# A change to a kernel

A Trainium2 kernel in raw Bass for eight cores. Each change is traced through the code before it is run; then its result is given, and at the end why.

## The inputs

From the reference program:

~~~python
D_MODEL = 1024
BATCH = 1
SEQ = 2048
DEPTH = 1
MIX_WIDTH = D_MODEL
HGRN_WIDTH = D_MODEL // 2
HGRN_EXPAND = 128
HGRN_HEADS = HGRN_WIDTH // HGRN_EXPAND
HGRN_DV = HGRN_WIDTH // HGRN_HEADS
HGRN_CHUNK = 64
FOX_WIDTH = MIX_WIDTH - HGRN_WIDTH
FOX_HEAD_DIM = 64
FOX_HEADS = FOX_WIDTH // FOX_HEAD_DIM
Q_BLOCK = 128
D_FF = 4 * D_MODEL
NORM_EPS = 1e-6
SPLIT_SIZES = (HGRN_WIDTH, HGRN_WIDTH, HGRN_WIDTH, HGRN_WIDTH,
               FOX_WIDTH, FOX_WIDTH, FOX_WIDTH, FOX_HEADS)
IN_COLS = sum(SPLIT_SIZES)
SPLIT_POINTS = tuple(int(v) for v in np.cumsum(SPLIT_SIZES)[:-1])
kernel_name = "hymba_hgrn2_fox_hybrid"
_drawn_inputs = setup_inputs
def setup_inputs(seed: int = 0) -> dict:
    key = jax.random.key(seed)
    ks = jax.random.split(key, 12)
    f32 = jnp.float32
    x = jax.random.normal(ks[0], (BATCH, SEQ, D_MODEL), f32)
    lower_bounds = 0.1 * jax.random.normal(ks[1], (DEPTH, HGRN_WIDTH), f32)
    norm1_w = 1.0 + 0.02 * jax.random.normal(ks[2], (DEPTH, D_MODEL), f32)
    w_in = jax.random.normal(ks[3], (DEPTH, D_MODEL, IN_COLS), f32) * D_MODEL ** -0.5
    fox_f_bias = jax.random.uniform(ks[4], (DEPTH, FOX_HEADS), f32, minval=0.0, maxval=3.0)
    q_norm_w = 1.0 + 0.02 * jax.random.normal(ks[5], (DEPTH, FOX_HEAD_DIM), f32)
    k_norm_w = 1.0 + 0.02 * jax.random.normal(ks[6], (DEPTH, FOX_HEAD_DIM), f32)
    hgrn_norm_w = 1.0 + 0.02 * jax.random.normal(ks[7], (DEPTH, HGRN_DV), f32)
    w_out = jax.random.normal(ks[8], (DEPTH, MIX_WIDTH, D_MODEL), f32) * MIX_WIDTH ** -0.5
    norm2_w = 1.0 + 0.02 * jax.random.normal(ks[9], (DEPTH, D_MODEL), f32)
    w_up = jax.random.normal(ks[10], (DEPTH, D_MODEL, D_FF), f32) * D_MODEL ** -0.5
    w_down = jax.random.normal(ks[11], (DEPTH, D_FF, D_MODEL), f32) * D_FF ** -0.5
    return {"x": x, "lower_bounds": lower_bounds, "norm1_w": norm1_w, "w_in": w_in,
            "fox_f_bias": fox_f_bias, "q_norm_w": q_norm_w, "k_norm_w": k_norm_w,
            "hgrn_norm_w": hgrn_norm_w, "w_out": w_out, "norm2_w": norm2_w,
            "w_up": w_up, "w_down": w_down}
def setup_inputs(seed=0):
    import zlib
    import numpy as np
    out = dict(_drawn_inputs(seed))
    spreads = {}
    factors = {'q_norm_w': 8.0, 'k_norm_w': 8.0, 'hgrn_norm_w': 6.681, 'norm2_w': 3.372}
    for name, (base, spread) in spreads.items():
        noise = np.random.default_rng([zlib.crc32(name.encode()), seed]).standard_normal(out[name].shape)
        drawn = base * np.exp(spread * noise) if base else spread * noise
        out[name] = __import__('jax').numpy.asarray(drawn.astype(out[name].dtype))
    for name, factor in factors.items():
        out[name] = (out[name] * factor).astype(out[name].dtype)
    return out
~~~

## The kernel

This version passes the check below. Parts that the changes do not touch are left out, as marked.

~~~python
from contextlib import ExitStack
import concourse.bass as bass
from concourse import mybir
F32 = mybir.dt.float32
F32R = mybir.dt.float32r
ALU = mybir.AluOpType
ACT = mybir.ActivationFunctionType
AX = mybir.AxisListType
CORES = 8
P = 128
BANK = 512
S = 2048
DM = 1024
DT = DM // P
TT = S // P
OWN = TT // CORES
EARLIER = TT - OWN
HH = 4
FH = 8
FD = 64
# ... lines 21 to 25 left out
LV = 7
LATE = 204 * 1024
HQ, HG, FQ, HF0, FK, FV, HI, HF, OUT0, OUT1 = range(10)
# ... lines 29 to 35 left out
PAIRS = DT // 2
POOL_PAIR = PAIRS - 2
SLOT = [g % 2 if g <= HF else (g + 1) % 2 if g <= OUT1 else (2, 1, 0)[(g - UP[0]) % 3] for g in range(GROUPS)]
BEFORE = [max((b for b in range(g) if SLOT[b] == SLOT[g]), default=None) for g in range(GROUPS)]
LAST = TT - 2
JOBS = [(g, n) for g in (HQ, HG, FQ, HF0, FK, FV) for n in range(OWN)] + [(g, n) for n in range(OWN, LAST) for g in (FK, FV)]
JOBS += [(g, n) for g in (FK, FV) for n in range(LAST, TT)] + [(HI, n) for n in range(OWN)]
TURNS = OWN
# ... lines 44 to 49 stand in the diff
PIECES = len(ROWS)
BOTH = PARTS
ROW_AT = [0, S - (BETWEEN + 1) * P]
SMALL = {"lb": BANK, "qk_w": 2 * FD, "hgrn_w": P, "f_bias": FH, "ff": DT * FH, "pad": FH * TT}
SMALL_AT = {name: sum(list(SMALL.values())[:i]) for i, name in enumerate(SMALL)}
# ... lines 55 to 79 left out
class Shared:
    def __init__(self, nc, ctx):
        def sb(name, shape, dt=F32):
            return ctx.enter_context(nc.sbuf_tensor(name, shape, dt))
        def sem(name):
            return ctx.enter_context(nc.semaphore(name))
# ... lines 86 to 94 left out
        self.ff = self.packed("ff").rearrange("p (d h) -> p d h", d=DT)
        self.pad = self.packed("pad")
        self.raw = sb("raw", [P, PAIRS, 2, BANK])
        self.w_hi = [sb(f"w_hi{k}", [P, DT, BANK], F32R) for k in range(2)]
        self.w_lo = [sb(f"w_lo{k}", [P, DT, BANK], F32R) for k in range(2)]
        self.rstd = sb("rstd", [P, TT])
# ... lines 101 to 104 left out
        self.banks = ctx.enter_context(nc.psum_tensor("banks", [P, 8, BANK], F32))
# ... lines 106 to 110 left out
        self.turn_stored, self.v_stored = ([sem(f"{n}_stored{k}") for k in range(2)] for n in ("turn", "v"))
    def packed(self, name):
        return self.small[:, SMALL_AT[name]:SMALL_AT[name] + SMALL[name]]
    def wait_used(self, eng, g):
# ... lines 115 to 118 left out
        elif g == HI:
            eng.wait_ge(self.i_ready, EARLIER)
# ... lines 121 to 129 left out
    def wait_lo(self, eng, g, k):
        if k == POOL_PAIR:
            eng.wait_ge(self.lo_pool, g + 1)
        else:
            eng.wait_ge(self.lo_dve, (PAIRS - 1) * g + (k if k < POOL_PAIR else k - 1) + 1)
def load_group(sp, c, weights, g, pairs=range(PAIRS)):
    for k in pairs:
        if g >= 1:
            c.wait_lo(sp, g - 1, k)
        sp.dma_start(c.raw[:, k], weights[SAME.get(g, g), :, 2 * k:2 * k + 2, :]).then_inc(c.raw_in[k], 16)
def cut_hi(nc, act, c, g, pairs=range(PAIRS)):
    for k in pairs:
        act.wait_ge(c.raw_in[k], 16 * (g + 1))
        if k == pairs[0] and BEFORE[g] is not None:
            c.wait_used(act, BEFORE[g])
        nc.scalar.copy(c.w_hi[SLOT[g]][:, 2 * k:2 * k + 2, :], c.raw[:, k]).then_inc(c.w_hi_done, 1)
def cut_lo(ops, c, g, k, done):
    ops.tensor_tensor(c.w_lo[SLOT[g]][:, 2 * k:2 * k + 2, :], c.raw[:, k], c.w_hi[SLOT[g]][:, 2 * k:2 * k + 2, :].bitcast(F32),
                      ALU.subtract).then_inc(done, 1)
def cut_lo_pool(nc, pool, c, g):
    pool.wait_ge(c.w_hi_done, PAIRS * g + POOL_PAIR + 1)
    cut_lo(nc.gpsimd, c, g, POOL_PAIR, c.lo_pool)
def cut_lo_dve(nc, dve, c, g, pairs=range(PAIRS)):
    for k in pairs:
        if k != POOL_PAIR:
            dve.wait_ge(c.w_hi_done, PAIRS * g + k + 1)
            cut_lo(nc.vector, c, g, k, c.lo_dve)
class Tiles:
    HALVES = (slice(0, DT // 2), slice(DT // 2, DT))
    ALL = slice(0, DT)
    def __init__(self, nc, ctx, arena, x):
        def sem(name):
            return ctx.enter_context(nc.semaphore("x_" + name))
        self.nc, self.x = nc, x
# ... lines 164 to 187 stand in the diff
    def cut_hi(self, act, c, m, half=None):
        ds, count = self.part(m, half)
        act.wait_ge(self.scaled_done, count)
        if 2 <= m < TT + 2:
            act.wait_ge(c.acc_ready, JOB[(FV, m - 2)] + 1)
        elif TT + 2 <= m < SECOND + 2:
            act.wait_ge(c.acc_ready, JOB[(HI, m - 2 - TT)] + 1)
        elif m >= SECOND + 2:
            act.wait_ge(c.i_ready, m - 2 - SECOND + 1)
        self.nc.scalar.copy(self.hi[:, m % 2, ds], self.raw[:, m % 2, ds]).then_inc(self.hi_done, 1)
    def cut_lo(self, dve, m, half=None):
        ds, count = self.part(m, half)
        dve.wait_ge(self.hi_done, count)
        self.nc.vector.tensor_tensor(self.lo[:, m % 2, ds], self.raw[:, m % 2, ds], self.hi[:, m % 2, ds].bitcast(F32),
                                     ALU.subtract).then_inc(self.lo_done, 1)
# ... lines 203 to 209 stand in the diff
                last = three_pass(self.nc, out, x_hi, x_lo, w_hi, w_lo, d == 0, d == DT - 1)
                continue
            if d % 2 == 0:
                pe.wait_ge(c.w_hi_done, PAIRS * g + d // 2 + 1)
            self.nc.tensor.matmul(out, x_hi, w_hi, start=d == 0, stop=False)
            self.nc.tensor.matmul(out, x_lo, w_hi, start=False, stop=False)
            if d % 2 == 1:
                c.wait_lo(pe, g, d // 2)
                for e in (d - 1, d):
                    last = self.nc.tensor.matmul(out, self.hi[:, m % 2, e, :], c.w_lo[SLOT[g]][:, e, :], start=False,
                                                 stop=e == DT - 1)
        return last
class WithinOwn:
    WIDTH = OWN * P
    FIRST, SECOND = range(4), range(4, LV + 1)
    def __init__(self, nc, c, ctx, arena, level_ps, small_ps, kdt):
        def sem(name):
            return ctx.enter_context(nc.semaphore("r_" + name))
# ... lines 228 to 236 left out
        (self.mask_step, self.blank, self.kept, self.turned, self.turn_out, self.lnf_done, self.b_done, self.eb_done, self.d_done, self.e_done,
         self.ql_done, self.k_done, self.kl_done, self.decay_done, self.a_ready, self.masked_done, self.a_done, self.kdt_ready,
         self.kdt_done, self.kv_ready, self.kv_done) = (sem(n) for n in (
# ... lines 240 to 277 left out
    def copy_turned(self, act, j):
        act.wait_ge(self.turned, j + 1)
        dst = (self.q, self.f)[j // OWN][:, :, OWN - 1 - j % OWN, :]
# ... lines 281 to 318 left out
    def dve_queries(self, dve, h, levels):
        for lvl in levels:
            if lvl < LV:
                dve.wait_ge(self.e_done, 8 * h + lvl + 1)
                dst, src, by = (self.halves(ap, lvl)[:, :, 1, :] for ap in (self.ql[:, lvl, :], self.flat(self.q, h), self.e[:, lvl, :]))
            else:
                dve.wait_ge(self.eb_done, h + 1)
                self.nc.vector.tensor_copy(self.c.decay[:, h:h + 1], self.eb[:, P - 1:P]).then_inc(self.decay_done, 1)
                dst, src, by = self.c.q_decayed[:, h, :], self.flat(self.q, h), self.eb[:]
# ... lines 328 to 340 left out
    def pool_keys(self, pool, h, levels):
        pool.wait_ge(self.k_done, h + 1)
        for lvl in levels:
            pool.wait_ge(self.e_done, 8 * h + lvl + 1)
            if lvl < LV:
                pool.wait_ge(self.a_ready, OWN * h)
                dst, src, by = (self.halves(ap, lvl)[:, :, 0, :] for ap in (self.kl[:, lvl, :], self.k[:], self.e[:, lvl, :]))
            else:
                pool.wait_ge(self.kdt_ready, h)
                dst, src, by = self.kd[:], self.k[:], self.e[:, LV, :]
            self.nc.gpsimd.tensor_tensor(dst, src, by, ALU.mult).then_inc(self.kl_done, 1)
# ... lines 352 to 368 left out
class HeadKeys:
# ... lines 370 to 373 left out
    def load_queries(self, sp, h):
        pair, dims = h // 2, slice(h % 2 * FD, (h % 2 + 1) * FD)
        src = self.q_in.rearrange("(part pair) p t -> pair p part t", part=2)[pair][dims]
        for half in range(2):
            sp.dma_start(self.q[half * FD:(half + 1) * FD].bitcast(F32), src).then_inc(self.q_loaded, 16)
    def load(self, sp, h, cols=slice(0, S)):
        pair, dims = h // 2, slice(h % 2 * FD, (h % 2 + 1) * FD)
        for part in range(2):
            sp.dma_start(self.kst[part * FD:(part + 1) * FD, cols].bitcast(F32),
                         self.k_in[part * FH // 2 + pair][dims, cols]).then_inc(self.kst_loaded, 16)
def first_pass(nc, c, ctx, block, tiles, arena, head_keys, inp, q_out, k_out, v_out, cum_out):
    def sb(name, shape, dt=F32):
        return arena.put("p_" + name, shape, dt)
    def sem(name):
        return ctx.enter_context(nc.semaphore("p_" + name))
    level_ps, small_ps = c.banks[:, 5:7].rearrange("p b (l t) -> p (b l) t", t=P), c.banks[:, 7]
    kdt = arena.late("p_kdt", [P, HH, P])
# ... lines 391 to 397 stand in the diff
    gate2 = sb("gate2", [P, 2, 2 * FH])
    gate, soft, sums_in, sums_ex = (sb(n, [P, FH, TT]) for n in ("gate", "soft", "sums_in", "sums_ex"))
    keep = sb("keep", [P, FH, TT])
    cb = sb("cb", [P, P])
    v_stage, cb_t = sb("v_stage", [P, 2, BANK]), sb("cb_t", [P, P])
    work, sig, normed, turned, qss, qrs = (arena.late("p_" + n, shape, dt) for n, shape, dt in (
        ("work", [P, BANK], F32), ("sig", [P, BANK], F32), ("normed", [P, 2, BANK], F32), ("turned", [P, 2, FH, P], F32R),
        ("qss", [P, FH], F32), ("qrs", [P, FH], F32)))
    ff_hi, ff_ready, lb_step, lb_act = (sem(n) for n in ("ff_hi", "ff_ready", "lb_step", "lb_act"))
    x_tok_in, x_squared, ss_step, rstd_done = (sem(n) for n in ("x_tok_in", "x_squared", "ss_step", "rstd_done"))
    squared, sig_done, f_sig, f_step, weighed, head_sums, head_rstd, normed_done, turn_hi = (sem(n) for n in (
        "squared_heads", "sig_done", "f_sig", "f_step", "weighed", "head_sums", "head_rstd", "normed_done", "turn_hi"))
    turn_ready, turn_out, g_step, gate_ready, gate_copied, gate_turned, gate_read, gate_split = (sem(n) for n in (
        "turn_ready", "turn_out", "g_step", "gate_ready", "gate_copied", "gate_turned", "gate_read", "gate_split"))
    gl_dve, gl_act, gl_pe = (sem(n) for n in ("gl_dve", "gl_act", "gl_pe"))
# ... lines 413 to 416 left out
    def part_of(n):
        h, part = divmod(n - OWN, 3)
        return (h, part) if h < HH else (None, None)
    @block.sync
    def _(sp):
# ... lines 422 to 426 left out
        def load_tokens(n):
            sp.wait_ge(x_squared, n)
            sp.dma_start(x_tok[:], inp["x_tok"][n]).then_inc(x_tok_in, 16)
        def store_v(n):
# ... lines 431 to 449 stand in the diff
        load_group(sp, c, inp["weights"], FK)
        load_group(sp, c, inp["weights"], FV)
        for r in range(TURNS):
            store_turn(r)
        tiles.load(sp, OWN + 1)
# ... lines 455 to 464 left out
        tiles.load(sp, TT)
        store_turn(TURNS + LAST - 1)
        tiles.load(sp, TT + 1)
        sp.wait_ge(within.a_done, OWN * HH)
        for k in range(2):
# ... lines 470 to 479 stand in the diff
        store_v(TT - 1)
        tiles.load(sp, SECOND)
        tiles.load(sp, SECOND + 1)
    @block.gpsimd
    def _(pool):
        def constants():
# ... lines 486 to 491 left out
            nc.gpsimd.memset(c.eps_fd[:], FD * EPS).then_inc(made, 1)
# ... lines 493 to 504 left out
        def token_rstd(n):
            pool.wait_ge(x_squared, n + 1)
            nc.gpsimd.tensor_tensor(ss[:, n:n + 1], ss[:, n:n + 1], c.eps_dm[:], ALU.add).then_inc(ss_step, 1)
            pool.wait_ge(ss_step, n + 1)
            nc.gpsimd.tensor_tensor(c.rstd[:, n:n + 1], ss[:, n:n + 1], c.neg_half[:, 0:1], ALU.pow).then_inc(rstd_done, 1)
        def rstd_of_heads(g, n):
# ... lines 511 to 513 left out
            nc.gpsimd.tensor_tensor(qrs[:], qss[:], c.eps_fd[:], ALU.add).then_inc(head_rstd, 1)
            pool.wait_ge(head_rstd, 3 * i + 1)
            nc.gpsimd.tensor_tensor(qrs[:], qrs[:], c.neg_half[:], ALU.pow).then_inc(head_rstd, 1)
            pool.wait_ge(head_rstd, 3 * i + 2)
            nc.gpsimd.tensor_tensor(qrs[:], qrs[:], c.rstd[:, n:n + 1].broadcast_to([P, FH]), ALU.mult).then_inc(head_rstd, 1)
        constants()
        cut_lo_pool(nc, pool, c, HQ)
        token_rstd(0)
        cut_lo_pool(nc, pool, c, HG)
        token_rstd(1)
        for g in (FQ, HF0):
            cut_lo_pool(nc, pool, c, g)
        for n in range(OWN):
            rstd_of_heads(FQ, n)
        for g in (FK, FV):
            cut_lo_pool(nc, pool, c, g)
        within.blank_keys(pool)
        for n in range(OWN):
            rstd_of_heads(FK, n)
        token_rstd(OWN)
        for n in range(OWN, TT):
            h, part = part_of(n)
# ... lines 536 to 545 left out
    def _(act):
        def square_x(n):
            act.wait_ge(x_tok_in, 16 * (n + 1))
            nc.scalar.activation(x_tok[:], x_tok[:], ACT.Square, accum_out=ss[:, n:n + 1]).then_inc(x_squared, 1)
        def square_heads(g, n):
# ... lines 551 to 557 stand in the diff
                act.wait_ge(c.turn_stored[r % 2], 16 * (r // 2))
            nc.scalar.copy(turned[:, r % 2, 0:PAIRS].rearrange("p g t -> p (g t)"), turn_ps[:, r % 2]).then_inc(turn_hi, 1)
# ... lines 560 to 566 stand in the diff
            act.wait_ge(gl_act, 1)
            nc.scalar.activation(soft[:], soft[:], ACT.Exp, scale=-1.0).then_inc(gl_act, 1)
# ... lines 569 to 601 stand in the diff
        for n in range(OWN):
            square_heads(FK, n)
            within.copy_turned(act, n)
        copy_turn(TURNS)
        within.copy_turned(act, OWN)
        tiles.cut_hi(act, c, OWN)
        within.copy_turned(act, OWN + 1)
        within.act_logs(act, 0)
        for n in range(OWN, TT):
            h, part = part_of(n)
            if n + 1 < TT:
                square_x(n + 1)
                tiles.cut_hi(act, c, n + 1)
            if part == 0:
                within.act_exponents(act, h, within.FIRST)
            elif part == 1:
# ... lines 618 to 637 stand in the diff
        def bank(g, n):
# ... lines 639 to 645 stand in the diff
        def output_gate(n):
            src = bank(HG, n)
            dve.wait_ge(sig_done, n + 1)
            nc.vector.scalar_tensor_tensor(c.g_own[:, n], src, c.rstd[:, n:n + 1], sig[:], ALU.mult, ALU.mult).then_inc(c.acc_free, 1)
            dve.wait_ge(c.acc_free, JOB[(HG, n)] + 1)
            by_head = c.g_own[:, n].rearrange("p (h e) -> p h e", h=HH)
            nc.vector.tensor_tensor(by_head, by_head, c.hgrn_w[:].unsqueeze(1).broadcast_to([P, HH, P]), ALU.mult).then_inc(g_step, 1)
        def forget(n):
            dst = within.f_tok[:, n]
            dve.wait_ge(f_sig, n + 1)
            nc.vector.tensor_tensor(dst, dst, c.one_less[:], ALU.mult).then_inc(c.acc_free, 1)
            dve.wait_ge(c.acc_free, JOB[(HF0, n)] + 1)
            nc.vector.tensor_tensor(dst, dst, c.lb[:], ALU.add).then_inc(f_step, 1)
        def inputs(n):
            nc.vector.tensor_scalar(c.v_own[:, n], bank(HI, n), c.rstd[:, n:n + 1], None, ALU.mult).then_inc(c.acc_free, 1)
        def weigh_heads(g, n):
            i, w = norm_index(g, n), int(g == FK)
            src = bank(g, n)
            dve.wait_ge(squared, i + 1)
            if i >= 2:
                dve.wait_ge(turn_ready, i - 1)
            nc.vector.tensor_tensor(heads(normed[:, i % 2]), heads(src), c.qk_w[:, w:w + 1, :].broadcast_to([P, FH, FD]),
                                    ALU.mult).then_inc(c.acc_free, 1)
            dve.wait_ge(head_rstd, 3 * i)
            nc.vector.tensor_reduce(qss[:], heads(work[:]), AX.X, ALU.add).then_inc(head_sums, 1)
        def norm_heads(g, n):
            i = norm_index(g, n)
            dve.wait_ge(c.acc_free, JOB[(g, n)] + 1)
# ... lines 674 to 676 left out
        def low_turn(r):
            dve.wait_ge(turn_hi, r + 1)
            high, low = (turned[:, r % 2, k * PAIRS:(k + 1) * PAIRS].rearrange("p g t -> p (g t)") for k in range(2))
            nc.vector.tensor_tensor(low, turn_ps[:, r % 2], high.bitcast(F32), ALU.subtract).then_inc(turn_out, 1)
        def value(n):
            src = bank(FV, n)
            if n >= 2:
                dve.wait_ge(c.v_stored[n % 2], 16 * (n // 2))
            nc.vector.tensor_scalar(v_stage[:, n % 2], src, c.rstd[:, n:n + 1], None, ALU.mult).then_inc(c.acc_free, 1)
        def gate_copy(n):
            dve.wait_ge(gate_ready, n + 1)
            if n >= 2:
                dve.wait_ge(gate_turned, n - 1)
            nc.vector.tensor_copy(gate_t[:, n % 2, :], misc[0:2 * FH, P:2 * P]).then_inc(gate_copied, 1)
        def gate_logits(n):
# ... lines 692 to 695 left out
            nc.vector.tensor_scalar(gate2[:, n % 2], misc[:, 2 * P:2 * P + 2 * FH], c.rstd[:, n:n + 1], None, ALU.mult).then_inc(gate_read, 1)
# ... lines 697 to 711 left out
        def gate_padded():
            dve.wait_ge(gl_pe, 1)
            nc.vector.tensor_tensor(cb[:], c.pad, misc[:, 0:P], ALU.subtract).then_inc(gl_dve, 1)
        def lower_bounds():
            dve.wait_ge(lb_act, 1)
            nc.vector.reciprocal(c.lb[:], c.one_less[:]).then_inc(lb_step, 1)
        def lower_bounds_left():
            dve.wait_ge(lb_step, 2)
            nc.vector.tensor_tensor(c.one_less[:], c.one_less[:], c.lb[:], ALU.mult).then_inc(lb_step, 1)
            dve.wait_ge(lb_step, 3)
            nc.vector.tensor_tensor(c.lb[:], c.one_less[:], c.one_less[:], ALU.subtract).then_inc(lb_step, 1)
            dve.wait_ge(lb_step, 4)
            nc.vector.tensor_scalar(c.one_less[:], c.lb[:], -1.0, 1.0, ALU.mult, ALU.add).then_inc(lb_step, 1)
            dve.wait_ge(lb_step, 5)
# ... lines 726 to 749 stand in the diff
        nc.vector.tensor_scalar(c.hgrn_w[:], c.hgrn_w[:], float(P) ** 0.5, None, ALU.mult).then_inc(c.dve_made, 1)
# ... lines 751 to 760 stand in the diff
        weigh_heads(FQ, 1)
        cut_lo_dve(nc, dve, c, FK, (0, 1))
        norm_heads(FQ, 1)
# ... lines 764 to 774 stand in the diff
        tiles.scale(dve, OWN)
        gate_logits(0)
        weigh_heads(FK, 0)
        norm_heads(FK, 0)
        gate_copy(1)
        weigh_heads(FK, 1)
        norm_heads(FK, 1)
        gate_logits(1)
        value(0)
        tiles.cut_lo(dve, OWN)
        low_turn(TURNS)
# ... lines 786 to 792 stand in the diff
            if part in (0, 1):
                within.dve_differences(dve, h, (within.FIRST, within.SECOND)[part])
            if n + 1 < TT:
                tiles.cut_lo(dve, n + 1)
            gate_logits(n)
# ... lines 798 to 826 stand in the diff
        within.dve_states(dve)
    @block.tensor
# ... lines 829 to 842 stand in the diff
                m = nc.tensor.matmul(misc[0:FH, P:2 * P], ff_cat[:, d, 0:FH], tiles.lo[:, n % 2, d, :], start=False, stop=d == DT - 1)
            m.then_inc(gate_ready, 1)
        def turn_gates(n):
            pe.wait_ge(gate_copied, n + 1)
            nc.tensor.transpose(misc[:, 2 * P:2 * P + 2 * FH], gate_t[:, n % 2, :], c.ident[0:2 * FH, 0:2 * FH]).then_inc(gate_turned, 1)
        def turn(r):
            pe.wait_ge(normed_done, r + 1)
            if r >= 2:
                pe.wait_ge(turn_out, r - 1)
            for pair in range(PAIRS):
                at = slice(pair * P, (pair + 1) * P)
                m = nc.tensor.transpose(turn_ps[:, r % 2, at], normed[:, r % 2, at], c.ident[:])
            m.then_inc(turn_ready, 1)
        def gate_products():
            pe.wait_ge(gl_dve, 5)
# ... lines 858 to 873 stand in the diff
        within.turn_tokens(pe, 0)
        job(FK, 1)
# ... lines 876 to 885 left out
        for n in range(OWN, LAST):
            h, part = part_of(n)
# ... lines 888 to 891 left out
            if part == 2:
                within.pe_levels(pe, h, 0)
                within.pe_key(pe, h)
            job(FV, n)
            if part == 2:
                within.pe_levels(pe, h, 1)
# ... lines 898 to 918 stand in the diff
STEPS = 2 * FH
MIXES = [[(t, d) for d in (4, 5, 6)] for t in (0, 1)] + [[(t, d) for d in range(4)] for t in (1, 0)] + [[(0, 7), (1, 7)]]
QUARTERS = [(t, k) for k in range(CW) for t in range(OWN)]
USES = [(kind, h, r) for h in range(FH - 1) for kind in ("score", "turn") for r in range(PIECES)]
USES += [("mix", 0, 0), ("score", FH - 1, 0), ("score", FH - 1, 1), ("mix", 0, 1)] + [("score", FH - 1, r) for r in range(2, PIECES)]
USES += [("turn", FH - 1, k) for k in range(4)] + [("mix", 0, 2)] + [("turn", FH - 1, k) for k in range(4, PIECES)]
USES += [("mix", 0, 3), ("mix", 0, 4)] + [("quarter", 0, j) for j in range(len(QUARTERS))]
USE = {use: i for i, use in enumerate(USES)}
def second_pass(nc, c, ctx, block, tiles, arena, head_keys, inp, v_in, cum_in, out):
    def sb(name, shape, dt=F32, over=None, skip=0):
        return arena.put("a_" + name, shape, dt, over=over and "a_" + over, skip=skip)
    def sem(name):
        return ctx.enter_context(nc.semaphore("a_" + name))
# ... lines 932 to 936 left out
    v_raw, vcat = sb("v_raw", [P, TT, 2, FD]), sb("vcat", [P, TT, 2, FD], F32R)
    cb = sb("cb", [P, 1, S])
    pt_hi, pt_lo = sb("pt_hi", [P, 2, BANK], F32R), sb("pt_lo", [P, 2, BANK], F32R)
# ... lines 940 to 955 left out
    acc = [c.banks[:, k] for k in range(2)]
    o_ps, e_ps, state_ps = (c.banks[:, k] for k in range(2, 5))
# ... lines 958 to 962 left out
        sem(n) for n in ("sig_done", "f_step", "f_done", "key_done", "ln_done", "lnf_hi_done", "lnf_lo_done", "e_ready",
                         "e_done", "kd_done", "state_done", "v_done"))
# ... lines 965 to 977 left out
    def turn_blocks(k):
        if k < BOTH:
            return [(qt, BETWEEN + 1 + 2 * k + j) for j in range(2) for qt in range(OWN)]
        return [(0, HT * (k - BOTH) + j) for j in range(HT)]
# ... lines 982 to 989 left out
    def _(sp):
# ... lines 991 to 1006 left out
        for s in range(EARLIER):
# ... lines 1008 to 1010 left out
            if s % 2 == 1:
                sp.wait_ge(s_ready, PIECES * (h + 1))
                head_keys.load(sp, h + 1)
                head_keys.load_queries(sp, h + 1)
                load_sums(h + 1)
                if h % 2 == 1:
# ... lines 1017 to 1023 stand in the diff
        sp.dma_start(w2[:], bcast(inp["norm2_w"], DM)).then_inc(w2_in, 16)
        for g in range(UP[0], GROUPS):
            load_group(sp, c, inp["weights"], g)
        for j, (t, k) in enumerate(QUARTERS):
# ... lines 1028 to 1031 left out
    def _(pool):
        def cut_values(h):
# ... lines 1034 to 1036 left out
            nc.gpsimd.tensor_copy(vcat[:, :, 0, :], v_raw[:, :, h % 2, :]).then_inc(v_hi, 1)
# ... lines 1038 to 1071 left out
    def _(act):
# ... lines 1073 to 1214 left out
    def _(dve):
# ... lines 1216 to 1225 left out
        def inputs(s):
            if s < EARLIER:
                dve.wait_ge(c.i_ready, s + 1)
                if s >= 2:
                    dve.wait_ge(state_done, s - 1)
                nc.vector.tensor_scalar(v[:, s % 2], acc[1][:], c.rstd[:, OWN + s:OWN + s + 1], None, ALU.mult).then_inc(v_done, 1)
        def score(h, *rs):
            for r in rs:
                qt, part = ROWS[r]
# ... lines 1235 to 1244 left out
                nc.vector.tensor_tensor_reduce(out=probabilities(qt, at, end), in0=ring("score", h, r)[:], in1=cb[:, 0, at:end],
                                               scale=1.0, scalar=start, op0=ALU.add, op1=ALU.min,
# ... lines 1247 to 1250 left out
                nc.vector.tensor_tensor(pt_lo[:, k % 2, :], ring("turn", h, k)[:], pt_hi[:, k % 2, :].bitcast(F32),
                                        ALU.subtract).then_inc(t_lo, 1)
        def finish(h):
# ... lines 1254 to 1256 left out
            two = o_ps[:, OWN * P:2 * OWN * P].rearrange("p (j part e) -> p j part e", part=2, e=FD)
            dst = c.fox[:, :, h * FD:(h + 1) * FD]
# ... lines 1259 to 1315 left out
        def hidden(b):
# ... lines 1317 to 1319 left out
            f_group, two = b // 2, slice(2 * (b % 2), 2 * (b % 2) + 2)
# ... lines 1321 to 1406 left out
    def _(pe):
        def half(g, s, i):
            if s < EARLIER:
# ... lines 1410 to 1413 left out
                ds = range(DT // 2) if i == 0 else range(DT // 2, DT)
# ... lines 1415 to 1445 left out
        def bank_free(use):
            if USE[use] >= ST_RING:
                kind, h, r = USES[USE[use] - ST_RING]
                pe.wait_ge({"score": scored, "turn": t_lo, "mix": mt_lo_done, "quarter": ht_lo_done}[kind], PIECES * h + r + 1)
        def scores(h, *rs):
            for r in rs:
                qt, part = ROWS[r]
# ... lines 1453 to 1457 left out
                bank = ring("score", h, r)
# ... lines 1459 to 1462 left out
                nc.tensor.matmul(bank[:], q[:, 1, mine], kst[:, at:end], start=False, stop=True).then_inc(s_ready, 1)
        def turn(h, *ks):
            for k in ks:
                bank_free(("turn", h, k))
                if k == 0:
                    pe.wait_ge(p_ready, 2 * h + 2)
                for i, (qt, key_tile) in enumerate(turn_blocks(k)):
                    m = nc.tensor.transpose(ring("turn", h, k)[:, i * P:(i + 1) * P],
                                            probabilities(qt, key_tile * P, (key_tile + 1) * P), c.ident[:])
                m.then_inc(t_ready, 1)
        def values(h, *ks):
            for k in ks:
                if k == 0:
# ... lines 1476 to 1488 stand in the diff
            for qt in range(OWN):
                m = nc.tensor.transpose(o_ps[:, (OWN + qt) * P:(OWN + qt + 1) * P], ot[:, qt * P:(qt + 1) * P], c.ident[:])
            m.then_inc(fold_ready, 1)
        def recurrence(i):
            t = OWN - 1 - i
            if i == 0:
                pe.wait_ge(e_done, EARLIER)
# ... lines 1496 to 1515 left out
        def project(t, k, *ds):
            g = OUT0 + k
            if ds[0] == HH:
                if k == 0:
                    pe.wait_ge(v_done if t else sig_done, EARLIER)
                else:
                    pe.wait_ge(mixed, HH * (OWN - t))
            for d in ds:
                pe.wait_ge(mt_lo_done, 1 + next(j for j, blocks in enumerate(MIXES) if (t, d) in blocks))
# ... lines 1525 to 1538 left out
        def up(f_group, hidden_tiles=range(HT), ds=range(DT)):
            g = UP[f_group]
            for k in hidden_tiles:
# ... lines 1542 to 1546 left out
                bank = up_ps[b % 4][:, (k % 2) * OWN * P:(k % 2 + 1) * OWN * P]
                for d in ds:
                    if k == hidden_tiles[0]:
                        c.wait_lo(pe, g, d // 2)
                    nc.tensor.matmul(bank, c.w_hi[SLOT[g]][:, d, hid], ht_hi[:, d, :], start=d == 0 and k % 2 == 0, stop=False,
                                     skip_group_check=True)
                    nc.tensor.matmul(bank, c.w_hi[SLOT[g]][:, d, hid], ht_lo[:, d, :], start=False, stop=False, skip_group_check=True)
                    m = nc.tensor.matmul(bank, c.w_lo[SLOT[g]][:, d, hid], ht_hi[:, d, :], start=False, stop=d == DT - 1,
                                         skip_group_check=True)
# ... lines 1556 to 1678 left out
        tiles = Tiles(nc, ctx, arena, inp["x_t"])
# ... lines 1680 to 1701 left out
def kernel(x, lower_bounds, norm1_w, w_in, fox_f_bias, q_norm_w, k_norm_w, hgrn_norm_w, w_out, norm2_w, w_up, w_down):
# ... lines 1703 to 1730 left out
    inp = {name: nc.dram_tensor("in_" + name, a.shape, mybir.dt.from_np(a.dtype), kind="ExternalInput").ap()
# ... lines 1732 to 1737 left out
~~~

## The check

Each version is built for the chip and then run in the instruction-level simulator with its race detector on. The run must end, and the outputs must be finite and agree with the reference within bounds. A version can fail by a data race, a semaphore race, a deadlock, NaN or inf, wrong values, a read of memory that it has not written, or a refusal by the build. The simulator fills memory that was never written with NaN and refuses most reads of bytes that still belong to an earlier tile.

## Change 1, to the kernel above

~~~diff
--- before.py
+++ after.py
@@ -44,6 +44,9 @@
 SECOND = TT + OWN
 BETWEEN = CORES - 1
 JOB = {job: j for j, job in enumerate(JOBS)}
+FIRST_BANK = {HQ: 0, HG: 2, FQ: 5, HF0: 0, FK: 5, FV: 0, HI: 0}
+ACC = [FIRST_BANK[g] + n if n < OWN else (n - LAST if n >= LAST else int(g == FV)) for g, n in JOBS]
+LEFT = [max((i for i in range(j) if ACC[i] == ACC[j]), default=None) for j in range(len(JOBS))]
 PARTS = S // BANK
 PLACE = [0, BETWEEN + 1, *range(1, BETWEEN + 1), *range(BETWEEN + 2, TT)]
 ROWS = [(0, part) for part in range(PARTS)] + [(1, part) for part in range(PARTS // 2, PARTS)]
@@ -164,24 +167,23 @@
         self.raw = arena.put("x_raw", [P, 2, DT, P])
         self.hi, self.lo = arena.put("x_hi", [P, 2, DT, P], F32R), arena.put("x_lo", [P, 2, DT, P], F32R)
         self.w1 = arena.put("x_w1", [P, DT])
-        self.first_in, self.x_in = ([sem(f"{n}{k}") for k in range(2)] for n in ("first_in", "in"))
+        self.first_in, self.x_in = ([sem(f"{n}{k}") for k in range(count)] for n, count in (("first_in", 2 * OWN), ("in", 2)))
         self.w1_in, self.w1_ready, self.scaled_done, self.hi_done, self.lo_done = (
             sem(n) for n in ("w1_in", "w1_ready", "scaled", "hi_done", "lo_done"))
-    def load_first(self, sp, half):
+    def load_first(self, sp, m, half):
         ds = self.HALVES[half]
-        sp.dma_start(self.raw[:, 0, ds], self.x[0][:, ds]).then_inc(self.first_in[half], 16)
+        sp.dma_start(self.raw[:, m, ds], self.x[m][:, ds]).then_inc(self.first_in[OWN * half + m], 16)
     def load(self, sp, m):
-        if m >= 2:
-            sp.wait_ge(self.lo_done, m)
+        sp.wait_ge(self.lo_done, m + 1)
         sp.dma_start(self.raw[:, m % 2], self.x[m % TT]).then_inc(self.x_in[m % 2], 16)
     def part(self, m, half):
-        return (self.ALL, m + 2) if half is None else (self.HALVES[half], half + 1)
+        return (self.ALL, m + 1 + OWN) if half is None else (self.HALVES[half], OWN * half + m + 1)
     def scale(self, dve, m, half=None):
         ds, _ = self.part(m, half)
-        if m == 0:
-            dve.wait_ge(self.first_in[half], 16)
+        if m < OWN:
+            dve.wait_ge(self.first_in[OWN * half + m], 16)
         else:
-            dve.wait_ge(self.x_in[m % 2], 16 * ((m + 1) // 2))
+            dve.wait_ge(self.x_in[m % 2], 16 * (m // 2))
         self.nc.vector.tensor_tensor(self.raw[:, m % 2, ds], self.raw[:, m % 2, ds],
                                      self.w1[:, ds].unsqueeze(2).broadcast_to([P, ds.stop - ds.start, P]),
                                      ALU.mult).then_inc(self.scaled_done, 1)
@@ -203,7 +205,7 @@
     def product(self, pe, c, out, g, m, first_use, ds=range(DT)):
         for d in ds:
             if d in (ds[0], DT // 2):
-                pe.wait_ge(self.lo_done, 1 if m == 0 and d < DT // 2 else m + 2)
+                pe.wait_ge(self.lo_done, m + 1 if m < OWN and d < DT // 2 else m + 1 + OWN)
             x_hi, x_lo = self.hi[:, m % 2, d, :], self.lo[:, m % 2, d, :]
             w_hi, w_lo = c.w_hi[SLOT[g]][:, d, :], c.w_lo[SLOT[g]][:, d, :]
             if not first_use:
@@ -391,7 +393,7 @@
     within = WithinOwn(nc, c, ctx, arena, level_ps, small_ps, kdt)
     x_tok, ss = sb("x_tok", [P, DM]), sb("ss", [P, TT])
     ff_cat = sb("ff_cat", [P, DT, 2 * FH], F32R)
-    acc = c.banks[:, 0:2]
+    acc = [c.banks[:, bank] for bank in ACC]
     turn_ps = c.banks[:, 2:4]
     misc = c.banks[:, 4]
     gate_t = sb("gate_t", [2 * FH, 2, P])
@@ -431,19 +433,19 @@
             sp.wait_ge(c.acc_free, JOB[(FV, n)] + 1)
             sp.dma_start(v_out[PLACE[n]], v_stage[:, n % 2]).then_inc(c.v_stored[n % 2], 16)
         sp.dma_start(tiles.w1[:], inp["norm1_w"]).then_inc(tiles.w1_in, 16)
-        tiles.load_first(sp, 0)
+        tiles.load_first(sp, 0, 0)
         load_group(sp, c, inp["weights"], HQ, (0,))
-        tiles.load_first(sp, 1)
-        load_group(sp, c, inp["weights"], HQ, (1, 2))
-        tiles.load(sp, 1)
-        load_group(sp, c, inp["weights"], HQ, (3,))
-        load_group(sp, c, inp["weights"], HG, (0, 1))
+        tiles.load_first(sp, 1, 0)
+        load_group(sp, c, inp["weights"], HQ, (1,))
+        tiles.load_first(sp, 0, 1)
+        tiles.load_first(sp, 1, 1)
+        load_group(sp, c, inp["weights"], HQ, (2, 3))
+        load_group(sp, c, inp["weights"], HG)
+        load_group(sp, c, inp["weights"], FQ, (0, 1))
         load_tokens(0)
-        load_group(sp, c, inp["weights"], HG, (2, 3))
+        load_group(sp, c, inp["weights"], FQ, (2, 3))
         load_tokens(1)
-        load_group(sp, c, inp["weights"], FQ, (0, 1))
         sp.dma_start(c.small[:], inp["small"]).then_inc(c.small_in, 16)
-        load_group(sp, c, inp["weights"], FQ, (2, 3))
         load_group(sp, c, inp["weights"], HF0)
         tiles.load(sp, OWN)
         load_tokens(OWN)
@@ -470,10 +472,11 @@
             sp.wait_ge(c.turn_stored[k], 16 * ((TURNS + TT - 2) // 2))
         head_keys.load(sp, 0, slice(0, S - 2 * P))
         head_keys.load_queries(sp, 0)
+        load_group(sp, c, inp["weights"], HF, (0, 1))
         store_turn(TURNS + LAST)
-        load_group(sp, c, inp["weights"], HF, (0, 1))
+        load_group(sp, c, inp["weights"], HF, (2,))
         store_v(LAST)
-        load_group(sp, c, inp["weights"], HF, (2, 3))
+        load_group(sp, c, inp["weights"], HF, (3,))
         store_turn(TURNS + TT - 1)
         sp.wait_ge(gl_act, 4)
         sp.dma_start(cum_out, cb_t[:]).then_inc(c.cum_stored, 16)
@@ -551,7 +554,7 @@
             act.wait_ge(rstd_done, n + 1)
             act.wait_ge(c.acc_ready, JOB[(g, n)] + 1)
             act.wait_ge(head_sums, norm_index(g, n))
-            nc.scalar.activation(work[:], acc[:, JOB[(g, n)] % 2, :], ACT.Square, scale=c.rstd[:, n:n + 1]).then_inc(squared, 1)
+            nc.scalar.activation(work[:], acc[JOB[(g, n)]], ACT.Square, scale=c.rstd[:, n:n + 1]).then_inc(squared, 1)
         def copy_turn(r):
             act.wait_ge(turn_ready, r + 1)
             if r >= 2:
@@ -560,7 +563,7 @@
         def sigmoid(g, n, dst, done, count):
             act.wait_ge(rstd_done, n + 1)
             act.wait_ge(c.acc_ready, JOB[(g, n)] + 1)
-            nc.scalar.activation(dst, acc[:, JOB[(g, n)] % 2, :], ACT.Sigmoid, scale=c.rstd[:, n:n + 1]).then_inc(done, 1)
+            nc.scalar.activation(dst, acc[JOB[(g, n)]], ACT.Sigmoid, scale=c.rstd[:, n:n + 1]).then_inc(done, 1)
         def log_sigmoid():
             act.wait_ge(gl_dve, 1)
             nc.scalar.activation(soft[:], gate[:], ACT.Abs).then_inc(gl_act, 1)
@@ -569,33 +572,33 @@
             act.wait_ge(gl_act, 2)
             nc.scalar.activation(soft[:], soft[:], ACT.Ln, bias=1.0).then_inc(gl_act, 1)
         def lower_bounds():
+            act.wait_ge(c.small_in, 16)
             act.wait_ge(lb_step, 1)
             nc.scalar.activation(c.one_less[:], c.one_less[:], ACT.Exp).then_inc(lb_act, 1)
         tiles.cut_hi(act, c, 0, 0)
-        cut_hi(nc, act, c, HQ, (0, 1))
+        cut_hi(nc, act, c, HQ, (0,))
+        tiles.cut_hi(act, c, 1, 0)
+        cut_hi(nc, act, c, HQ, (1,))
         tiles.cut_hi(act, c, 0, 1)
-        cut_hi(nc, act, c, HQ, (2,))
-        cut_hi(nc, act, c, HQ, (3,))
-        tiles.cut_hi(act, c, 1)
-        cut_hi(nc, act, c, HG, (0, 1))
+        tiles.cut_hi(act, c, 1, 1)
+        cut_hi(nc, act, c, HQ, (2, 3))
+        cut_hi(nc, act, c, HG)
+        cut_hi(nc, act, c, FQ)
         square_x(0)
-        cut_hi(nc, act, c, HG, (2, 3))
         square_x(1)
-        cut_hi(nc, act, c, FQ, (0, 1))
         sigmoid(HG, 0, sig[:], sig_done, 0)
-        cut_hi(nc, act, c, FQ, (2, 3))
         act.wait_ge(g_step, 1)
         sigmoid(HG, 1, sig[:], sig_done, 1)
-        lower_bounds()
-        act.wait_ge(c.small_in, 16)
-        nc.scalar.copy(ff_cat[:, :, 0:FH], c.ff).then_inc(ff_hi, 1)
         cut_hi(nc, act, c, HF0)
         square_heads(FQ, 0)
         square_heads(FQ, 1)
-        cut_hi(nc, act, c, FK)
+        cut_hi(nc, act, c, FK, (0, 1))
+        lower_bounds()
+        nc.scalar.copy(ff_cat[:, :, 0:FH], c.ff).then_inc(ff_hi, 1)
+        cut_hi(nc, act, c, FK, (2, 3))
+        copy_turn(0)
         square_x(OWN)
         sigmoid(HF0, 0, within.f_tok[:, 0], f_sig, 0)
-        copy_turn(0)
         sigmoid(HF0, 1, within.f_tok[:, 1], f_sig, 1)
         cut_hi(nc, act, c, FV)
         copy_turn(1)
@@ -618,20 +621,22 @@
                 within.act_exponents(act, h, within.SECOND)
                 within.act_decay(act, h)
             square_heads(FK, n)
+            if n == TT - 1:
+                cut_hi(nc, act, c, HI, (0, 1))
             copy_turn(TURNS + n - 1)
             if part == 2:
                 within.act_key(act, h)
             if part == 2 and h + 1 < HH:
                 within.act_logs(act, h + 1)
-        cut_hi(nc, act, c, HI, (0, 1))
+        cut_hi(nc, act, c, HI, (2, 3))
         log_sigmoid()
-        cut_hi(nc, act, c, HI, (2, 3))
         tiles.cut_hi(act, c, TT)
         copy_turn(TURNS + TT - 1)
+        tiles.cut_hi(act, c, TT + 1)
+        cut_hi(nc, act, c, HF, (0, 1))
         act.wait_ge(gl_pe, 2)
         nc.scalar.copy(cb_t[:], misc[:, P:2 * P]).then_inc(gl_act, 1)
-        tiles.cut_hi(act, c, TT + 1)
-        cut_hi(nc, act, c, HF)
+        cut_hi(nc, act, c, HF, (2, 3))
         tiles.cut_hi(act, c, SECOND)
     @block.vector
     def _(dve):
@@ -639,7 +644,7 @@
             j = JOB[(g, n)]
             dve.wait_ge(rstd_done, n + 1)
             dve.wait_ge(c.acc_ready, j + 1)
-            return acc[:, j % 2, :]
+            return acc[j]
         def recurrence_query(n):
             nc.vector.tensor_scalar(within.q_tok[:, n], bank(HQ, n), c.rstd[:, n:n + 1], float(P) ** -0.5, ALU.mult,
                                     ALU.mult).then_inc(c.acc_free, 1)
@@ -726,24 +731,23 @@
         dve.wait_ge(tiles.w1_in, 16)
         nc.vector.tensor_scalar(tiles.w1[:], tiles.w1[:], float(DM) ** 0.5, None, ALU.mult).then_inc(tiles.w1_ready, 1)
         dve.wait_ge(tiles.w1_ready, 1)
-        tiles.scale(dve, 0, 0)
-        tiles.cut_lo(dve, 0, 0)
-        cut_lo_dve(nc, dve, c, HQ, (0,))
-        tiles.scale(dve, 0, 1)
-        cut_lo_dve(nc, dve, c, HQ, (1,))
-        tiles.cut_lo(dve, 0, 1)
-        tiles.scale(dve, 1)
+        for n in range(OWN):
+            tiles.scale(dve, n, 0)
+            tiles.cut_lo(dve, n, 0)
+            cut_lo_dve(nc, dve, c, HQ, (n,))
+        for n in range(OWN):
+            tiles.scale(dve, n, 1)
+        for n in range(OWN):
+            tiles.cut_lo(dve, n, 1)
         cut_lo_dve(nc, dve, c, HQ, (3,))
-        tiles.cut_lo(dve, 1)
-        cut_lo_dve(nc, dve, c, HG, (0, 1))
+        cut_lo_dve(nc, dve, c, HG)
+        cut_lo_dve(nc, dve, c, FQ)
         recurrence_query(0)
-        cut_lo_dve(nc, dve, c, HG, (3,))
         recurrence_query(1)
         dve.wait_ge(c.pool_made, 13)
         for dst, src in ((c.ident_r, c.ident), (c.later_r, c.later), (c.beyond_r, c.beyond)):
             nc.vector.tensor_copy(dst[:], src[:]).then_inc(c.dve_made, 1)
         nc.vector.tensor_tensor(c.upto_r[:], c.ones[:], c.later[:], ALU.subtract).then_inc(c.dve_made, 1)
-        cut_lo_dve(nc, dve, c, FQ, (0, 1))
         dve.wait_ge(c.small_in, 16)
         nc.vector.tensor_scalar(c.qk_w[:, 0, :], c.qk_w[:, 0, :], -1.0, None, ALU.mult).then_inc(c.dve_made, 1)
         nc.vector.tensor_scalar(c.qk_w[:, 1, :], c.qk_w[:, 1, :], float(FD) ** 0.5, None, ALU.mult).then_inc(c.dve_made, 1)
@@ -751,10 +755,7 @@
         nc.vector.tensor_tensor(c.one_less[:], c.lb[:], c.lb[:], ALU.subtract).then_inc(lb_step, 1)
         dve.wait_ge(c.dve_made, 7)
         output_gate(0)
-        cut_lo_dve(nc, dve, c, FQ, (3,))
-        lower_bounds()
         output_gate(1)
-        lower_bounds_left()
         cut_lo_dve(nc, dve, c, HF0)
         weigh_heads(FQ, 0)
         norm_heads(FQ, 0)
@@ -764,11 +765,13 @@
         cut_lo_dve(nc, dve, c, FK, (3,))
         dve.wait_ge(ff_hi, 1)
         nc.vector.tensor_tensor(ff_cat[:, :, FH:2 * FH], c.ff, ff_cat[:, :, 0:FH].bitcast(F32), ALU.subtract).then_inc(ff_ready, 1)
+        lower_bounds()
+        low_turn(0)
+        lower_bounds_left()
         forget(0)
         forget(1)
-        low_turn(0)
+        cut_lo_dve(nc, dve, c, FV, (0, 1))
         within.blanks(dve)
-        cut_lo_dve(nc, dve, c, FV, (0, 1))
         low_turn(1)
         cut_lo_dve(nc, dve, c, FV, (3,))
         gate_copy(0)
@@ -786,7 +789,8 @@
         value(1)
         for n in range(OWN, TT):
             h, part = part_of(n)
-            gate_copy(n)
+            if n < TT - 1:
+                gate_copy(n)
             tiles.scale(dve, n + 1)
             if part == 0:
                 within.dve_sums(dve, h)
@@ -798,29 +802,32 @@
             if n == TT - 1:
                 gate_biased()
             weigh_heads(FK, n)
+            if n == LAST:
+                gate_copy(TT - 1)
             if part in (0, 1):
                 within.dve_queries(dve, h, (within.FIRST, within.SECOND)[part])
             if part == 2:
                 within.dve_within(dve, h, 0)
             elif n >= OWN + 3 and (n - OWN) % 3 == 0 and (n - OWN) // 3 <= HH:
                 within.dve_within(dve, (n - OWN) // 3 - 1, 1)
+            if n == TT - 1:
+                cut_lo_dve(nc, dve, c, HI, (0, 1))
             norm_heads(FK, n)
             low_turn(TURNS + n - 1)
             if n < LAST:
                 value(n)
-        cut_lo_dve(nc, dve, c, HI, (0, 1))
+        cut_lo_dve(nc, dve, c, HI, (3,))
+        value(LAST)
         gate_sums()
-        value(LAST)
-        cut_lo_dve(nc, dve, c, HI, (3,))
         tiles.cut_lo(dve, TT)
+        low_turn(TURNS + TT - 1)
         tiles.scale(dve, TT + 1)
-        low_turn(TURNS + TT - 1)
-        gate_padded()
         value(TT - 1)
         tiles.cut_lo(dve, TT + 1)
+        gate_padded()
+        inputs(0)
+        cut_lo_dve(nc, dve, c, HF, (0, 1))
         tiles.scale(dve, SECOND)
-        cut_lo_dve(nc, dve, c, HF, (0, 1))
-        inputs(0)
         cut_lo_dve(nc, dve, c, HF, (3,))
         tiles.cut_lo(dve, SECOND)
         inputs(1)
@@ -829,14 +836,14 @@
     def _(pe):
         def job(g, n, ds=range(DT)):
             j = JOB[(g, n)]
-            if ds[0] == 0 and j >= 2:
-                pe.wait_ge(c.acc_free, j - 1)
-            m = tiles.product(pe, c, acc[:, j % 2, :], g, n + TT if g == HI else n, n == 0, ds)
+            if ds[0] == 0 and LEFT[j] is not None:
+                pe.wait_ge(c.acc_free, LEFT[j] + 1)
+            m = tiles.product(pe, c, acc[j], g, n + TT if g == HI else n, n == 0, ds)
             if ds[-1] == DT - 1:
                 m.then_inc(c.acc_ready, 1)
         def gates(n):
             pe.wait_ge(ff_ready, 1)
-            pe.wait_ge(tiles.lo_done, n + 2)
+            pe.wait_ge(tiles.lo_done, n + 1 + OWN)
             pe.wait_ge(gate_read, n)
             for d in range(DT):
                 nc.tensor.matmul(misc[0:2 * FH, P:2 * P], ff_cat[:, d, :], tiles.hi[:, n % 2, d, :], start=d == 0, stop=False)
@@ -858,16 +865,13 @@
             pe.wait_ge(gate_read, TT)
             nc.tensor.matmul(misc[:, 0:P], c.later[:], gate[:].rearrange("p h n -> p (h n)"), start=True, stop=False)
             nc.tensor.matmul(misc[:, 0:P], c.ones[:], sums_ex[:].rearrange("p h n -> p (h n)"), start=False, stop=True).then_inc(gl_pe, 1)
-        job(HQ, 0)
-        pe.wait_ge(c.pool_made, 13)
-        job(HQ, 1)
-        for g in (HG, FQ):
-            for n in range(OWN):
-                job(g, n)
-        job(HF0, 0)
-        job(HF0, 1, range(DT // 2))
-        turn(0)
-        job(HF0, 1, range(DT // 2, DT))
+        for g in (HQ, HG, FQ, HF0):
+            for k in range(PAIRS):
+                for n in range(OWN):
+                    job(g, n, range(2 * k, 2 * k + 2))
+                if (g, k) == (HF0, PAIRS - 2):
+                    pe.wait_ge(c.pool_made, 13)
+                    turn(0)
         job(FK, 0)
         turn(1)
         gates(0)
@@ -898,21 +902,21 @@
         for n in range(LAST, TT):
             gates(n)
             job(FK, n, range(DT // 2))
+            turn(TURNS + n - 1)
+            job(FK, n, range(DT // 2, DT))
             turn_gates(n)
-            job(FK, n, range(DT // 2, DT))
-            turn(TURNS + n - 1)
         job(FV, LAST)
         job(FV, TT - 1, range(DT // 2))
         turn(TURNS + TT - 1)
-        gate_products()
         job(FV, TT - 1, range(DT // 2, DT))
         job(HI, 0, range(DT // 2))
+        gate_products()
+        job(HI, 0, range(DT // 2, DT))
         pe.wait_ge(gl_dve, 6)
         nc.tensor.transpose(misc[:, P:2 * P], cb[:], c.ident[:]).then_inc(gl_pe, 1)
-        job(HI, 0, range(DT // 2, DT))
         job(HI, 1)
         pe.wait_ge(c.acc_free, len(JOBS) - 1)
-        tiles.product(pe, c, acc[:, 0, :], HF, SECOND, True, range(DT // 2))
+        tiles.product(pe, c, c.banks[:, 0], HF, SECOND, True, range(DT // 2))
         pe.wait_ge(c.acc_free, len(JOBS))
         within.pe_states(pe)
 ST_RING = 3
@@ -1017,7 +1021,7 @@
                     load_values((h + 1) // 2)
             if s == 3:
                 load_group(sp, c, inp["weights"], OUT0)
-        sp.wait_ge(tiles.lo_done, SECOND + EARLIER + 1)
+        sp.wait_ge(tiles.lo_done, SECOND + EARLIER + OWN)
         sp.dma_start(x[:], inp["x_tok"][0:OWN].rearrange("t p d -> p t d")).then_inc(x_in, 16)
         load_group(sp, c, inp["weights"], OUT1)
         sp.wait_ge(v_cut, FH)
@@ -1476,13 +1480,18 @@
                     pe.wait_ge(v_cut, h + 1)
                     pe.wait_ge(fin, h)
                 pe.wait_ge(t_lo, PIECES * h + k + 1)
-                blocks, width = turn_blocks(k), OWN * P if k < BOTH else P
-                for j in range(BANK // width):
-                    key_tile = blocks[j * width // P][1]
-                    for part in (pt_hi, pt_lo):
-                        m = nc.tensor.matmul(o_ps[:, 0:width], vcat[:, key_tile].rearrange("p two e -> p (two e)"),
-                                             part[:, k % 2, j * width:(j + 1) * width], start=k == 0 and j == 0 and part is pt_hi,
-                                             stop=False, skip_group_check=True)
+                blocks = turn_blocks(k)
+                if k < BOTH:
+                    for j in range(2):
+                        for part in (pt_hi, pt_lo):
+                            m = nc.tensor.matmul(o_ps[:, 0:OWN * P], vcat[:, blocks[OWN * j][1]].rearrange("p two e -> p (two e)"),
+                                                 part[:, k % 2, j * OWN * P:(j + 1) * OWN * P],
+                                                 start=k == 0 and j == 0 and part is pt_hi, stop=False, skip_group_check=True)
+                else:
+                    for j, (_, key_tile) in enumerate(blocks):
+                        for part, half in ((pt_hi, 0), (pt_lo, 0), (pt_hi, 1)):
+                            m = nc.tensor.matmul(o_ps[0:FD, 0:P], vcat[:, key_tile, half, :], part[:, k % 2, j * P:(j + 1) * P],
+                                                 start=False, stop=False, skip_group_check=True)
                 m.then_inc(pv_done, 1)
         def fold(h):
             pe.wait_ge(o_copied, h + 1)
~~~

### Trace

1. The hunks, in order.
 - Constants: FIRST_BANK, ACC and LEFT give every job a PSUM bank (HQ 0/1, HG 2/3, FQ 5/6, HF0 0/1, FK 5/6 for own tiles, FV and HI 0/1).
 - Tiles: four first_in semaphores, halves for tiles 0 and 1, new lo_done and x_in counts.
 - product: lo_done thresholds. acc becomes a list of banks.
 - SP: the order of the first loads; HF loads near the end.
 - ACT: acc[JOB]; lower_bounds waits small_in; the early order of cut_hi, square_x and sigmoid; HI and HF cuts moved.
 - DVE: early order, lower_bounds and low_turn(0) moved, gate_copy(TT-1) moved into n == LAST, the tail reordered.
 - PE: job waits LEFT, gates count, HQ to HF0 interleaved by pair, the tail reordered.
 - Second pass: SP lo_done count; values for one query tile use 64-column stationary operands.
 - The gpsimd block has no hunk.

2. Tile counts. DVE issues scale/cut_lo (0,0), (1,0), then scales (0,1), (1,1), then lows (0,1), (1,1). part gives 1, 2, 3, 4, so scaled_done, hi_done and lo_done all run 1..4 in the same order on ACT (0,0), (1,0), (0,1), (1,1). Tile 2 is count 5 = m+1+OWN. load(2) waits lo_done 3, which is tile 0's second half; load(3) waits 4; load(16) waits 17, which is tile 14. x_in for m=2 is 16*(2//2)=16, the first increment on x_in[0]; m=4 asks for 32. The second pass's last tile is SECOND+EARLIER-1, whose count is SECOND+EARLIER+OWN, as the SP line now says. These agree.

3. Banks. JOB numbers: HQ 0,1; HG 2,3; FQ 4,5; HF0 6,7; FK 8,9; FV 10,11; n=2..13 take 12..35; FK14, FK15, FV14, FV15 are 36..39; HI 40,41. LEFT: HF0,0 gives 0 (wait 1), FK,0 gives 4 (wait 5), FK15 in bank 1 gives FV13=35 (wait 36, from value(13)), FV14 gives 36, HI 0 gives 38. DVE frees in JOB order: queries, gates, FQ, forget, FK, value. So each count names the right reader.

4. Does turn(0) hit HG's bank 2? turn waits normed_done 1. norm_heads(FQ, 0) stands on DVE after output_gate(0), which waited sig_done (the ACT read) and then its own acc_free. Both reads are over. turn(1) on bank 3 likewise follows output_gate(1).

5. PE pair interleave. job(HQ,0,(0,1)) with first_use waits w_hi_done and wait_lo, then job(HQ,1,(0,1)) uses the same pair through three_pass. The two open groups sit in different banks, so neither first matmul clears the other's bits (the Trainium skill's PSUM page: the zero region is one bank by quadrants). Fine.

6. Early ACT order against SP and Pool. ACT now issues, after HQ:
 `cut_hi(nc, act, c, HG)`, `cut_hi(nc, act, c, FQ)`, `square_x(0)`.
 With HQ=0, HG=1, FQ=2, the FQ cut at k=2 does `act.wait_ge(c.raw_in[k], 16 * (g + 1))`, i.e. raw_in[2] >= 48. Three loads of raw pair 2 are needed: HQ, HG, FQ.
 SP: `load_group(sp, c, inp["weights"], FQ, (2, 3))` does `c.wait_lo(sp, g - 1, k)` with g-1=1, k=2. k == POOL_PAIR (4-2=2), so it waits `c.lo_pool` >= 2.
 lo_pool is incremented by cut_lo_pool only: HQ gives 1, HG gives 2.
 Pool, unchanged: `constants()`, `cut_lo_pool(nc, pool, c, HQ)`, `token_rstd(0)`, `cut_lo_pool(nc, pool, c, HG)`. token_rstd(0) begins `pool.wait_ge(x_squared, n + 1)`, i.e. x_squared >= 1.
 x_squared is incremented by ACT's square_x, whose first call stands behind the whole FQ cut.

7. Is the loop real? ACT waits raw_in[2] 48; SP's FQ pair 2 load waits lo_pool 2; Pool waits x_squared 1; ACT issues square_x(0) only after the FQ cut. Can any other line break it? raw_in[2] grows only in load_group. square_x is called on ACT only. The old order had square_x(0) after HG (0, 1) and square_x(1) before any FQ cut, so Pool could go on to HG. The token load itself is no obstacle: load_tokens(0) is issued before FQ (2, 3), but ACT does not reach its use. Each engine's waits block its own program order, so no schedule avoids the cycle.

8. Does an earlier fault precede it? Up to there HQ completes: lo pairs 0, 1, 3 on DVE and 2 on Pool, tile halves done. wait_used(HQ) is left out, but PE's HQ jobs need only those. PE's HG then stops at pair 2 on lo_pool 2; DVE passes its HG cuts and FQ 0, 1, then stops at FQ 3, since that load sits behind the blocked one. No unordered access shows there: raw pairs are reloaded only after their lows, HG goes to banks 2 and 3, and nobody else uses those yet.

9. Remaining places, briefly.
 - gate_copy(15) at n=14 needs gates(15), which needs gate_read 15 from gate_logits(14), issued earlier on DVE, and lo_done 18 from cut_lo(15), also earlier. It closes.
 - cut_hi(HI, (0, 1)) at n=15 follows square_heads(FK, 15), so the FK jobs are done; the body of wait_used for FK is left out.
 - Tail: gate_products needs gl_dve 5 from gate_sums, gate_padded precedes inputs(0), and HI 0's second half follows gate_products; no loop.
 - New values: o_ps[0:FD, 0:P] takes M=64, so quadrants 0 and 1, with start False on columns already started by k=0; it keeps hi×hi, lo×hi and hi×lo. Whether the fold adds rows 64..127 correctly is in left-out lines, though those rows still hold the earlier blocks' low part.
 - Whether within.turn_tokens uses banks 5/6 is not printed.

10. Weighing. The cycle of step 7 is certain on every schedule and is met near the start of the first pass, before any output. The unseen bank use in step 9 is only possible and lies later. The forecast is that the run stops with ACT, SP, Pool, DVE and PE all waiting: a deadlock.

Verdict before the run: it deadlocks (chance of passing: 3 in 100).

### Result

The version deadlocked.

~~~text
DeadlockException: Deadlock detected!
simulate(): machine quiescent with 35 timeline(s) still parked — deadlock:
  core 0 I-1147: parked on SemWait { wait: SyncWait { sync_type: semaphore, id: 104, ant_name: Some("w_hi_done"), wait_mode: sem_ge_imm, wait_value: Some(12), wait_reg: None }, receive_overhead_ns: 7 }
  core 0 I-117: parked on SemWait { wait: SyncWait { sync_type: semaphore, id: 105, ant_name: Some("lo_pool"), wait_mode: sem_ge_imm, wait_value: Some(2), wait_reg: None }, receive_overhead_ns: 0 }
  core 0 I-2024: parked on SemWait { wait: SyncWait { sync_type: semaphore, id: 105, ant_name: Some("lo_pool"), wait_mode: sem_ge_imm, wait_value: Some(2), wait_reg: None }, receive_overhead_ns: 29 }
[cut]
~~~

## Trying a fix

Steps 6 and 7 found this cycle. The two `lo_pool` waits for 2 match SP's FQ pair 2 load and PE's HG pair 2; `w_hi_done` 12 = 4*2+3+1 is DVE's FQ pair 3. The message is cut before `x_squared`. Pool must cut HG before `token_rstd(0)`.

~~~diff
--- before.py
+++ after.py
@@ -522,6 +522,6 @@
         constants()
         cut_lo_pool(nc, pool, c, HQ)
+        cut_lo_pool(nc, pool, c, HG)
         token_rstd(0)
-        cut_lo_pool(nc, pool, c, HG)
         token_rstd(1)
         for g in (FQ, HF0):
~~~

Pool's HG cut waits only for w_hi_done 7, which ACT supplies before FQ, so SP can load FQ pair 2 and ACT reaches square_x(0). token_rstd(1) may stay before Pool's FQ cut, since square_x(1) needs FQ's high parts but none of its lows. No count changes. The remaining risk is a hidden fault in left-out lines: the level products in banks 5 and 6, or the fold after the narrower value products. Chance of passing: 85 in 100.

The patched version passed the check.

The pass confirms that swapping Pool's two lines cures the ring in the simulator; the version was not run on a chip. The cause's "Pool must cut HG before `token_rstd(0)`" is too strong: `square_x(0)` before ACT's FQ pair 2 cut would also break the ring.

## Why change 1 failed

The rule comes from the code: each engine passes its own waits in program order, so a wait also holds back all later work on that engine.

The passing kernel had the same Pool order. It was protected by ACT, which issued `square_x(0)` after only HG pairs 0 and 1, and `square_x(1)` before any FQ cut. The waits are real semaphore waits, so a chip would hang too: the Trainium skill's hang page names unsatisfiable waits as a cause.

The trace in hindsight. The forecast was right, by the right cause. Steps 6 and 7 decided it, by setting the unchanged Pool order against the new ACT order. Step 8 also foresaw where PE and DVE would stop, which fits the counts in the message. The printed part of the message shows neither ACT's wait on `raw_in[2]` nor Pool's on `x_squared`; those two links come from the code, and the pass after the swap bears them out.

Step 9 rested on left-out lines for `wait_used`, the fold's use of rows 64 to 127, and the banks of `within.turn_tokens`. The failing run tests none of them. The patched version keeps the same bank map, values and tail order, so its pass settles them for the simulator only.

To carry over. When work is reordered on one engine, list each wait, on any engine, changed or not, that sits before work the moved instructions need. Here a Pool wait for `x_squared` stood ahead of the HG cut that freed the raw buffer ACT was waiting to see reloaded.
